# Network layer: convolution, gated recurrent heads, output projection and gated feed-forward

A Trainium2 kernel in Tile, and a series of changes to it. Each change is traced through the code, then its result is given.

The kernel runs one layer over 320 tokens held feature-major in blocks of 128, with the operands of `block_matmul` each split into a high and a low F32R part that are multiplied in three products. Weights stream through `wst` and `wsp` with three slots per tag, and `block_matmul` accumulates each output block in the PSUM tile it is given; the PSUM pools `ps_p`, `ps_t` and `ps_g` have 2, 2 and 4 slots. Side work such as some of the norms and the head tails runs as generator jobs, which `tick` advances between dense matmuls and queues behind the latest of them with `tc.issue_after(dense[0])`. The feed-forward half starts up blocks before the norm factor `rb2` exists, so their PSUM tiles wait until `up_block` multiplies them by it. Semaphores and slot releases come from the scheduler's dependency tracking.

## The inputs

The reference program's inputs, by name, type and shape:

~~~text
x_prompt: float32 [1, 256, 2048]
x_sample: float32 [1, 64, 2048]
state_conv: float32 [1, 1, 30, 1024]
state_qkv_conv: float32 [1, 1, 3, 3072]
state_gdn: float32 [1, 1, 8, 128, 128]
state_ffn_conv: float32 [1, 1, 2, 11264]
g_pre_mix: float32 [1, 2048]
w_in: float32 [1, 2048, 6160]
w_dw: float32 [1, 31, 1024]
b_dw: float32 [1, 1024]
gn_g: float32 [1, 1024]
gn_b: float32 [1, 1024]
w_sc: float32 [1, 4, 3072]
a_log: float32 [1, 8]
dt_bias: float32 [1, 8]
onorm_g: float32 [1, 128]
w_out: float32 [1, 2048, 2048]
g_post_mix: float32 [1, 2048]
g_pre_ffn: float32 [1, 2048]
w_up: float32 [1, 2048, 11264]
w_ffn_dw: float32 [1, 3, 11264]
b_ffn_dw: float32 [1, 11264]
w_down: float32 [1, 5632, 2048]
g_post_ffn: float32 [1, 2048]
~~~

## The kernel

This version passes the check below. Parts that the changes do not touch are left out, as marked.

~~~python
from contextlib import ExitStack
import numpy as np
import concourse.bass as bass
import concourse.tile as tile
from concourse import mybir
from concourse._compat import with_exitstack
F32 = mybir.dt.float32
F32R = mybir.dt.float32r
AF = mybir.ActivationFunctionType
ALU = mybir.AluOpType
AX = mybir.AxisListType
PSUM = bass.MemoryType.PSUM
DRAM = bass.MemoryType.DRAM
P = 128
D = 2048
KB = D // P
TP = 256
TS = 64
T = TP + TS
NH = 8
NFB = 44
NQ = 4
QB = NFB // NQ
EPS = 1e-6
HALF = 1024
NWARM = 12
GAP = 20
PRI_J = 1500
LAG_GATE = 60
LAG_CONV = 400
LAG_STAT = 120
LAG_HEAD = 60
LAG_PAIR = 30
LAG_BASE = 280
LAG_NORM = 60
LAG_WAIT = 12
LAG_DECAY = 30
PLAN = "c0 g h0 h1 c1 z0 c2 z1 h2 h3 z2 z3 c3 h4 h5 c4 z4 h6 h7 c5 z5 c6 z6 z7 c7"
PAR = {}
# ... lines 40 to 47 left out
NPAR = _o
NGV = 64
FPAR = {"w_f": (0, 88 * 3), "b_f": (88 * 3, 88), "s_ffn": (88 * 4, 88 * 2)}
NFP = 88 * 6
CST = {}
_o = 0
for _n, _w in (("ident", 128), ("tri", 128), ("strict", 128), ("ones", 128), ("m16", 128), ("m32", 128),
               ("tri2", 128), ("strict2", 128), ("half", 128)):
    CST[_n] = (_o, _w)
    _o += _w
NCST = _o
NCST1 = CST["tri2"][0]
K1 = 12
FIRST = (8, 0, 24, 16)
FIRST_V = 32
NFIRST = len(FIRST)
FW = NFIRST * P
KORDER = (0, 1, 2, 3, 4, 5, 8, 9, 10, 11, 12, 13, 6, 7, 14, 15)
S_ = 4
def chunk_constants():
    i = np.arange(P)
    c = np.zeros((P, NCST), np.float32)
    def put(name, m):
        o, w = CST[name]
        c[:, o:o + w] = m
    put("ident", np.eye(P))
    put("tri", i[:, None] <= i[None, :])
    put("strict", i[:, None] > i[None, :])
    put("ones", 1.0)
    same = i[:, None] // TS == i[None, :] // TS
    put("tri2", same & (i[:, None] <= i[None, :]))
    put("strict2", same & (i[:, None] > i[None, :]))
    put("half", 0.5)
    for name, b in (("m16", 16), ("m32", 32)):
        r, q = i[:, None] // b, i[None, :] // b
        put(name, (r % 2 == 0) & (q == r + 1))
    return c
@with_exitstack
def trunk_kernel(ctx, tc, ins, outs):
    nc = tc.nc
    V, S, G, PE = nc.vector, nc.scalar, nc.gpsimd, nc.tensor
    PRI_W = 600
    boost = [0]
    PRI_E = 3000
    dense = [None, 0]
    jobs = []
    def advance(job):
        with tc.issue_after(dense[0]), tc.high_priority(offset=PRI_J):
            try:
                wait, job[2], job[3] = next(job[1])
                job[0] = dense[1] + wait
            except StopIteration:
                jobs.remove(job)
    def start(gen, wait, g=0, t=0):
        job = [dense[1] + wait, gen, g, t]
        jobs.append(job)
        return job
    def finish(job):
        while any(j is job for j in jobs):
            advance(job)
    def tick(mm):
        dense[0] = mm.ins
        dense[1] += 1
        if dense[1] % GAP == 0:
            g = t = 0
            for job in sorted(jobs, key=lambda j: j[0]):
                if job[0] <= dense[1] and g + job[2] <= 4 and t + job[3] <= 2:
                    g += job[2]
                    t += job[3]
                    advance(job)
    const = ctx.enter_context(tc.tile_pool(name="const", bufs=1))
    wst = ctx.enter_context(tc.tile_pool(name="wst", bufs=3))
    wsp = ctx.enter_context(tc.tile_pool(name="wsp", bufs=3))
    act = ctx.enter_context(tc.tile_pool(name="act", bufs=1))
    small = ctx.enter_context(tc.tile_pool(name="small", bufs=2))
    ps_p = ctx.enter_context(tc.tile_pool(name="ps_p", bufs=2, space=PSUM))
    ps_t = ctx.enter_context(tc.tile_pool(name="ps_t", bufs=2, space=PSUM))
    ps_g = ctx.enter_context(tc.tile_pool(name="ps_g", bufs=4, space=PSUM))
    dram = ctx.enter_context(tc.tile_pool(name="dram", bufs=1, space=DRAM))
    par = const.tile([P, NPAR], F32, tag="par", name="par")
    cst = const.tile([P, NCST1], F32, tag="cst", name="cst")
    gpar = const.tile([P, 16], F32, tag="gpar", name="gpar")
    def pv(name, a=None, b=None):
        o, w = PAR[name]
        if a is None:
            return par[:, o:o + w]
        return par[:, o + a:o + (a + 1 if b is None else b)]
    def cv(name, n=P, m=P):
        o, _ = CST[name]
        return cst[0:n, o:o + m] if o < NCST1 else cst2[0:n, o - NCST1:o - NCST1 + m]
    pre = []
    ready = {}
    def load_dma(src):
        w = wst.tile([P, HALF], F32, tag="w", name="w")
        dst = w[:, 0:src.free_size()]
        if len(src.shape) == 3:
            dst = dst.rearrange("p (a f) -> p a f", a=src.shape[1])
        nc.sync.dma_start(dst, src)
        return w
    def split_w(w, width, pool=None):
        pool = pool or wsp
        hi = pool.tile([P, HALF], F32R, tag="whi", name="whi")
        lo = pool.tile([P, HALF], F32R, tag="wlo", name="wlo")
        S.copy(hi[:, 0:width], w[:, 0:width])
        V.tensor_tensor(lo[:, 0:width], w[:, 0:width], hi[:, 0:width].bitcast(F32), ALU.subtract)
        return hi, lo
    def load_split(src, width, pool=None):
        with tc.high_priority(offset=boost[0]):
            return split_w(load_dma(src), width, pool)
    def block_matmul(ps, src, rhs, nks, final=True):
        nk = sum(nks)
        k0 = 0
        for nk_part in nks:
            hi, lo = load_split(src[:, k0 * P:(k0 + nk_part) * P], nk_part * P)
            for j in range(nk_part):
                xh, xl = rhs(k0 + j)
                wh = hi[:, j * P:(j + 1) * P]
                tick(PE.matmul(ps, wh, xh, start=(k0 + j == 0), stop=False))
                tick(PE.matmul(ps, wh, xl, start=False, stop=False))
            for j in range(nk_part):
                xh, xl = rhs(k0 + j)
                tick(PE.matmul(ps, lo[:, j * P:(j + 1) * P], xh, start=False, stop=(final and k0 + j == nk - 1)))
            k0 += nk_part
    def split_act(hi, lo, x):
        S.copy(hi, x)
        V.tensor_tensor(lo, x, hi.bitcast(F32), ALU.subtract)
    nhalf = const.tile([P, 8], F32, tag="nhalf", name="nhalf")
    G.memset(nhalf, -0.5)
    wz = const.tile([P, 512], mybir.dt.bfloat16, tag="wz", name="wz")
    G.memset(wz, 0.0)
    warm = const.tile([P, 1], F32, tag="warm", name="warm")
    S.activation(warm, nhalf[:, 0:1], AF.Silu)
    def rstd(accs):
        pst = ps_g.tile([P, 512], F32, tag="g", name="pst")
        for i, a in enumerate(accs):
            for c, o in enumerate((0, 128, 192)):
                mm = PE.matmul(pst[:, c:c + 1], a[:, o:o + P], cv("ones", P, 1), start=(i == 0 and c == 0),
                          stop=(i == len(accs) - 1), skip_group_check=True)
        rr = small.tile([P, 3], F32, tag="rr", name="rr")
        V.tensor_scalar(rr, pst[:, 0:3], 1.0 / D, EPS, ALU.mult, ALU.add)
        G.tensor_tensor(rr, rr, nhalf[:, 0:3], ALU.pow)
        return rr, mm
    def rstd_rows(rr):
        psb = ps_g.tile([P, 512], F32, tag="g", name="psb")
        for c, (o, n) in enumerate(((0, 128), (128, 128), (256, 64))):
            mm = PE.matmul(psb[:, o:o + n], rr[:, c:c + 1].to_broadcast((P, P)), cv("ident")[:, P - n:P], start=True, stop=True)
        return psb[:, 0:T], mm
    def keep_warm(ps, n, after=None):
        with ExitStack() as e:
            if after is not None:
                e.enter_context(tc.issue_after(after.ins))
            for _ in range(n):
                PE.matmul(ps, wz[:, 0:P], wz, start=True, stop=True)
    hi_t = [act.tile([P, T], F32R, tag=f"hh{k}", name=f"hh{k}") for k in range(KB)]
    lo_t = [act.tile([P, T], F32R, tag=f"hl{k}", name=f"hl{k}") for k in range(KB)]
    rb = act.tile([P, T], F32, tag="rb", name="rb")
    b_hi, b_lo = [None] * KB, [None] * KB
    def split_mix(i, x):
        b_hi[i] = act.tile([P, T], F32R, tag=f"bh{i}", name=f"bh{i}")
        b_lo[i] = act.tile([P, T], F32R, tag=f"bl{i}", name=f"bl{i}")
        split_act(b_hi[i], b_lo[i], x)
    def hx(k):
        return hi_t[k], lo_t[k]
    def in_block(b, name):
        if b in ready:
            return ready.pop(b)
        ps = ps_p.tile([P, 512], F32, tag="p", name=name)
        block_matmul(ps[:, 0:T], ins["w_in"][b], hx, (8, 8))
        return ps
    def gate_products(wz):
        psba = ps_p.tile([P, 512], F32, tag="p", name="psba")
        for k in range(KB):
            tick(PE.matmul(psba[:, 0:T], wz[:, k, :], hi_t[k], start=(k == 0), stop=False))
            tick(PE.matmul(psba[:, 0:T], wz[:, k, :], lo_t[k], start=False, stop=(k == KB - 1)))
        return psba
    pa = ctx.enter_context(ExitStack())
    with tc.tile_pool(name="xp", bufs=1) as xp:
        xt = [xp.tile([P, 4, T], F32, tag=f"x{i}", name=f"xt{i}") for i in range(4)]
        wg = []
        def load_x(k0, k1):
            nc.sync.dma_start(xt[k0 // 4][:, k0 % 4:k0 % 4 + k1 - k0, :], ins["x"][:, k0:k1, :])
        def load_first(k0, k1):
            nc.sync.dma_start(wg[-1][:, (k0 % 2) * FW:(k0 % 2 + k1 - k0) * FW], ins["w_first"][:, k0 * FW:k1 * FW])
        with tc.high_priority():
            nc.scalar.dma_start(par[:, 0:NGV], ins["par"][:, 0:NGV])
            for k in range(0, KB, 2):
                wg.append(wst.tile([P, HALF], F32, tag="w", name="w"))
# ... lines 235 to 238 left out
            wba = xp.tile([P, KB, 16], F32, tag="wba", name="wba")
            nc.sync.dma_start(wba, ins["w_ba"])
        wbz = xp.tile([P, KB, P], F32R, tag="wbz", name="wbz")
# ... lines 242 to 245 left out
        psw = ps_g.tile([P, 512], F32, tag="g", name="psw")
        with tc.high_priority(offset=PRI_E):
            keep_warm(psw, NWARM)
            last = {}
            def then(eng, fn, *args, **kw):
                with ExitStack() as e:
                    if eng in last:
                        e.enter_context(tc.issue_after(last[eng].ins))
                    last[eng] = fn(*args, **kw)
            def split_part(hi, lo, w, o, n):
                then(S, S.copy, hi[:, o:o + n], w[:, o:o + n])
                then(V, V.tensor_tensor, lo[:, o:o + n], w[:, o:o + n], hi[:, o:o + n].bitcast(F32), ALU.subtract)
            ssum = xp.tile([P, 2, T], F32, tag="ssum", name="ssum")
            def squares(k):
                x = xt[k // 4][:, k % 4:k % 4 + 2, :]
                if k == 0:
                    then(S, S.activation, ssum, x, AF.Square)
                else:
                    sq = xp.tile([P, 2, T], F32, tag="sq", bufs=2, name="sq")
                    then(S, S.activation, sq, x, AF.Square)
                    then(V, V.tensor_tensor, ssum, ssum, sq, ALU.add)
            for k in range(KB):
# ... lines 268 to 271 left out
                if k % 2 == 0:
                    pre.append((wsp.tile([P, HALF], F32R, tag="whi", name="whi"), wsp.tile([P, HALF], F32R, tag="wlo", name="wlo")))
# ... lines 274 to 283 left out
        for i, b in enumerate(FIRST):
            pool = (ps_t, ps_g)[i // 2]
            ready[b] = pool.tile([P, 512], F32, tag=pool.name[-1], name="ps_first")
# ... lines 287 to 299 left out
        def first_norm():
            rr, _ = rstd([ssum[:, 0, :], ssum[:, 1, :]])
            yield 36, 1, 0
            S.copy(rb, rstd_rows(rr)[0])
# ... lines 304 to 308 left out
    cb = pa.enter_context(tc.tile_pool(name="cb", bufs=2, reuse_waits="tile"))
    gd = pa.enter_context(tc.tile_pool(name="gd", bufs=2, reuse_waits="tile"))
    gate = {}
    cst2 = act.tile([P, NCST - NCST1], F32, tag="bl7", name="cst2")
    nc.sync.dma_start(cst2, ins["cst"][:, NCST1:NCST])
    def gates():
        baT = cb.tile([32, 3, P], F32, tag="un", bufs=1, name="baT").rearrange("p c f -> p (c f)")
        V.tensor_tensor(baT[:, 0:T], psba[0:32, 0:T], rb[0:32, :], ALU.mult)
        V.tensor_tensor(baT[:, T:T + TS], psba[0:32, TP:T], rb[0:32, TP:T], ALU.mult)
        ba = const.tile([P, 3, 16], F32, tag="ba", name="ba")
        yield LAG_WAIT, 0, 1
        pst = ps_t.tile([P, 512], F32, tag="t", name="pst_ba")
# ... lines 321 to 325 left out
        beta = const.tile([P, 3, NH], F32, tag="beta", name="beta")
        S.activation(beta, ba[:, :, 0:8], AF.Sigmoid)
        gt = const.tile([P, 3, NH], F32, tag="gt", name="gt")
        dtb = gpar[:, 8:16].unsqueeze(1).to_broadcast((P, 3, NH))
        ax = small.tile([P, 3, NH], F32, tag="ax", bufs=1, name="ax")
        V.tensor_tensor(ax, ba[:, :, 8:16], dtb, ALU.add)
        na = small.tile([P, 3, NH], F32, tag="na", bufs=1, name="na")
        V.scalar_tensor_tensor(na, ax, -1.0, ax, ALU.mult, ALU.min)
        ex = small.tile([P, 3, NH], F32, tag="ex", bufs=1, name="ex")
        S.activation(ex, na, AF.Exp)
        ea = small.tile([P, NH], F32, tag="ea", bufs=1, name="ea")
        S.activation(ea, gpar[:, 0:8], AF.Exp)
        sden = small.tile([P, 3, NH], F32, tag="sden", bufs=1, name="sden")
        V.tensor_scalar(sden, ex, 2.0, None, ALU.add)
        V.reciprocal(sden, sden)
        V.tensor_tensor(sden, sden, ex, ALU.mult)
        s2 = small.tile([P, 3, NH], F32, tag="s2", bufs=1, name="s2")
        V.tensor_tensor(s2, sden, sden, ALU.mult)
        pl = small.tile([P, 3, NH], F32, tag="pl", bufs=1, name="pl")
# ... lines 345 to 348 left out
        V.scalar_tensor_tensor(pl, ax, 0.0, pl, ALU.max, ALU.add)
        V.scalar_tensor_tensor(gt, pl, -1.0, ea.unsqueeze(1).to_broadcast((P, 3, NH)), ALU.mult, ALU.mult)
        eG = const.tile([P, 3, NH], F32, tag="eG", name="eG")
        neG = const.tile([P, 3, NH], F32, tag="neG", name="neG")
        kdec = const.tile([P, 3, NH], F32, tag="kdec", name="kdec")
        eGl = const.tile([P, 3, NH], F32, tag="eGl", name="eGl")
        E = [act.tile([P, T], F32, tag=f"bh{8 + h}", name=f"E{h}") for h in range(NH)]
        yield LAG_GATE, 1, 0
        psg = ps_g.tile([P, 512], F32, tag="g", name="psg")
        pg = psg[:, 0:72].rearrange("p (c f) -> p c f", c=3)
        for j, pair_ in enumerate((("tri", "tri2"), ("strict", "strict2"), ("ones", "half"))):
            PE.matmul(pg[:, 0:2, j * 8:(j + 1) * 8], cv(pair_[0]), gt[:, 0:2, :], start=True, stop=True)
            PE.matmul(pg[:, 2, j * 8:(j + 1) * 8], cv(pair_[1]), gt[:, 2, :], start=True, stop=True)
        for j, t in enumerate((eG, kdec, eGl)):
            S.activation(t, pg[:, :, j * 8:(j + 1) * 8], AF.Exp)
# ... lines 364 to 366 left out
        for c, h0, w in ((0, 0, 4), (1, 0, 4), (2, 0, 8), (0, 4, 4), (1, 4, 4)):
            rg = gd.tile([P, 512], F32, tag="wtp", name="rg")
            eg = gd.tile([P, 512], F32, tag="wtp", name="eg")
            n = 512 // w
            if c < 2:
                rg3, mask = rg.rearrange("p (h i) -> p h i", i=n), cv("tri").unsqueeze(1).to_broadcast((P, w, n))
                g3 = gt[:, c, h0:h0 + w].unsqueeze(2).to_broadcast((P, w, n))
            else:
                rg3 = rg.rearrange("p (a b i) -> p a b i", b=2, i=n)
                mask = cv("tri2").rearrange("p (b i) -> p b i", b=2).unsqueeze(1).to_broadcast((P, 4, 2, n))
                g3 = gt[:, c, :].rearrange("p (a b) -> p a b", b=2).unsqueeze(3).to_broadcast((P, 4, 2, n))
            V.tensor_tensor(rg3, mask, g3, ALU.mult)
            yield LAG_DECAY, 1, 0
            psd = ps_g.tile([P, 512], F32, tag="g", name="psd")
            PE.matmul(psd, cv("strict"), rg, start=True, stop=True)
            S.activation(eg, psd, AF.Exp)
            for j in range(w):
                m = cv("tri") if c < 2 else cv("tri2")[:, (j % 2) * n:(j % 2 + 1) * n]
                G.tensor_tensor(E[h0 + j][:, c * P:c * P + n], eg[:, j * n:(j + 1) * n], m, ALU.mult)
        gate.update(beta=beta, eG=eG, neG=neG, kdec=kdec, eGl=eGl, E=E)
    nqkv = const.tile([P, 24, 2, 3], F32, tag="nqkv", name="nqkv")
    ubufs = [cb.tile([P, 380], F32, tag=f"ub{i}", bufs=1, name=f"ub{i}") for i in range(3)]
    for u in ubufs:
        G.memset(u[:, 0:30], 0.0)
    def conv_block(b):
        psg_ = in_block(8 + b, "psgate")
        ub = ubufs[b % 3]
        with tc.high_priority(offset=PRI_E):
            sg = cb.tile([P, T], F32, tag="sg", name="sg")
# ... lines 396 to 398 left out
        psv = in_block(b, "psv")
        with tc.high_priority(offset=PRI_E):
            G.tensor_copy(ub[:, 286:316], pv("s_conv", b * 30, (b + 1) * 30))
            V.tensor_tensor(ub[:, 30:286], psv[:, 0:TP], sg[:, 0:TP], ALU.mult)
# ... lines 403 to 405 left out
        cvt = cb.tile([P, 350], F32, tag="cvt", name="cvt")
# ... lines 407 to 410 left out
    def conv_tail(b, cvt):
        pt = ps_t.tile([P, 512], F32, tag="t", name="pt_c")
        st = cb.tile([P, 3, 6], F32, tag="bst", name="bst")
        gv = cb.tile([P, 3, 2], F32, tag="gvar", name="gvar")
# ... lines 415 to 419 left out
        rs = cb.tile([P, 3], F32, tag="grs", name="grs")
        G.tensor_scalar(rs, gv[:, :, 1], EPS, None, ALU.add)
        G.tensor_tensor(rs, rs, nhalf[:, 0:3], ALU.pow)
        nm = cb.tile([P, 3], F32, tag="gnm", name="gnm")
        V.scalar_tensor_tensor(nm, gv[:, :, 0], -1.0, rs, ALU.mult, ALU.mult)
        un = cb.tile([P, 3, P], F32, tag="un", bufs=1, name="un")
# ... lines 426 to 428 left out
        pt2 = ps_t.tile([P, 512], F32, tag="t", name="pt_c2")
        for c, o in ((2, 192), (1, 128), (0, 0)):
            PE.transpose(pt2[:, o:o + P], un[:, c, :], cv("ident"))
        af = cb.tile([P, T], F32, tag="t320", bufs=2, name="af")
        S.activation(af, pt2[:, 0:T], AF.Silu, scale=pv("gn_g", b), bias=pv("gn_b", b))
        split_mix(b, af)
    qbufs = [cb.tile([P, 326], F32, tag=f"qb{i}", bufs=1, name=f"qb{i}") for i in range(2)]
    for u in qbufs:
        G.memset(u[:, 0:3], 0.0)
    NS = 2
    ssqs = [const.tile([P, 2, S_ + 1], F32, tag=f"ssq{i}", name=f"ssq{i}") for i in range(2)]
    kdss = [gd.tile([P, 2, P], F32, tag=f"kds{i}", bufs=1, name=f"kds{i}") for i in range(2)]
    for t in kdss:
        G.memset(t, 0.0)
    NI = S_ + 1
    SCR = 128 * 128 + 128
    nscr = [dram.tile([NI, SCR], F32, tag=f"nsp{i}", name=f"nsp{i}") for i in range(2)]
    wscr = [dram.tile([2 * NI, SCR], F32, tag=f"wsp{i}", name=f"wsp{i}") for i in range(2)]
    zt = wst.tile([P, HALF], F32, tag="w", name="zt")
# ... lines 448 to 452 left out
    def qkv_block(b, dst, dsts, i):
        psq = in_block(16 + b, "psq")
        qb = qbufs[i % 2]
        with tc.high_priority(offset=PRI_E):
# ... lines 457 to 461 left out
            cq = cb.tile([P, 323], F32, tag="cq", name="cq")
# ... lines 463 to 467 left out
    def gdn_pre(h, st):
        s = h % NS
        if s == 0:
            st["kqs"] = gd.tile([P, 2, P], F32, tag="kqs", name="kqs")
            st["vts"] = gd.tile([P, P], F32, tag="vts", bufs=1, name="vts")
        kq = gd.tile([P, 2, TP], F32, tag="kq", bufs=4, name="kq")
        vT = gd.tile([P, TP], F32, tag="vT", bufs=1, name="vT")
        cols = slice(s * TS, (s + 1) * TS)
        qkv_block(8 + h, kq[:, 0, :], st["kqs"][:, 0, cols], h)
        qkv_block(h, kq[:, 1, :], st["kqs"][:, 1, cols], h + 1)
        qkv_block(16 + h, vT, st["vts"][:, cols], h)
        return kq, vT
    def gdn_tail(h, st, kq, vT):
# ... lines 481 to 483 left out
        if s == 0:
            st["kd"] = gd.tile([P, S_, P], F32, tag="kd", name="kd")
            st["vh"] = gd.tile([P, NI, P], F32, tag="vh", name="vh")
            st["at"] = gd.tile([P, NI, P], F32, tag="at", name="at")
            st["sc"] = gd.tile([P, 6, NI], F32, tag="sc", name="sc")
            st["np"] = gd.tile([P, NI, P], F32, tag="np", name="np")
# ... lines 490 to 494 left out
        tkq = ps_t.tile([P, 512], F32, tag="t", name="tkq")
        tv = ps_g.tile([P, 512], F32, tag="g", name="tv")
        tk, tq, tvs = ([p[:, o + c * P:o + (c + 1) * P] for c in range(2)] for p, o in ((tkq, 0), (tkq, 256), (tv, 0)))
        if s:
            tv2 = ps_g.tile([P, 512], F32, tag="g", name="tv2")
# ... lines 500 to 512 left out
        tq6 = gd.tile([P, 2, 3], F32, tag="tq6", name="tq6")[:, :, 0:nch]
# ... lines 514 to 531 left out
        pk = ps_g.tile([P, 512], F32, tag="g", name="pk")
# ... lines 533 to 535 left out
        if s:
            pks = ps_g.tile([P, 512], F32, tag="g", name="pks")
            PE.matmul(pks[:, 0:256].rearrange("p (a b) -> p a b", a=2), kqs[:, 0, :], kqs, start=True, stop=True)
        E = gate["E"]
# ... lines 540 to 548 left out
    def blocks(scr, n):
        nb = n // 16
        return scr.rearrange("a (b x) -> (a b) x", b=nb)[:, 0:16 * n] \
            .rearrange("a (r i) -> a r i", i=n)[:, :, 0:16]
    def base_inverse(bt, st):
# ... lines 554 to 556 left out
        dn_t = gd.tile([nb, 272], F32, tag="dn", bufs=1, name="dn")
        wi_t = gd.tile([nb, 272], F32, tag="wi", bufs=1, name="wi")
        tmp_t = gd.tile([nb, 512], F32, tag="tmp", bufs=1, name="tmp")
# ... lines 560 to 582 left out
        wtp = gd.tile([P, 2, NI, P], F32, tag="wtp", name="wtp")
        nc.sync.dma_start(wtp.rearrange("p a b f -> p (a b) f"), wscr[i][:, 0:16384].rearrange("a (p f) -> p a f", f=128))
        st["w"] = wtp
    zs = gd.tile([P, NI, P], F32, tag="zs", bufs=1, name="zs")
    def halves(x, w, i):
        return x.rearrange("p a (b e w) -> p a b e w", e=2, w=w)[:, :, :, i, :]
    def levels(st):
        N, W, TT = st["np"], st["w"][:, 0, :, :], st["w"][:, 1, :, :]
        for name, w in (("m16", 16), ("m32", 32)):
            nm = gd.tile([P, NI, P], F32, tag="nm", bufs=1, name="nm")
# ... lines 593 to 595 left out
            def out(name):
                return ps_g.tile([P, 512], F32, tag="g", name=name)[:, 0:NI * 64].rearrange("p (a b w) -> p a b w", a=NI, w=w)
# ... lines 598 to 611 left out
        pz = ps_g.tile([P, 512], F32, tag="g", name="pz")[:, 0:256].rearrange("p (a f) -> p a f", a=S_)
# ... lines 613 to 616 left out
        px = ps_g.tile([P, 512], F32, tag="g", name="px")[0:64, 0:256].rearrange("p (a f) -> p a f", a=S_)
# ... lines 618 to 620 left out
    def post(i, st):
# ... lines 622 to 626 left out
        def pair_tile(tag, n=2):
            return gd.tile([P, n, P], F32, tag=tag, bufs=1, name=tag)
        def bank(name, n):
            return ps_g.tile([P, 512], F32, tag="g", name=name)[:, 0:n * P].rearrange("p (a f) -> p a f", a=n)
# ... lines 631 to 633 left out
        so = gd.tile([P, NI], F32, tag="so", name="so")
        def square(a, junk):
            S.activation(junk, ot[:, a, :], AF.Square, accum_out=so[:, a:a + 1])
        def new_values(c, rhs):
            p = bank("pvn", 2)
            vn = pair_tile("vn")
            for s in range(2):
                PE.matmul(p[:, s, :], W[:, 2 * s + c, :], rhs[s], start=True, stop=True)
            for s in range(2):
                S.activation(vn[:, s, :], p[:, s, :], AF.Identity, scale=cc[:, 2 * s + c:2 * s + c + 1])
            return vn
        def outputs(c, vn):
            p = bank("po", 4)
            for s in range(2):
                PE.matmul(p[:, 2 + s, :], kd[:, 2 * s + c, :], vn[:, s, :], start=True, stop=True)
            for s in range(2):
                PE.matmul(p[:, s, :], at[:, 2 * s + c, :], vn[:, s, :], start=True, stop=True)
            return p
# ... lines 652 to 702 left out
        t1 = gd.tile([P, NI], F32, tag="t1", name="t1")
# ... lines 704 to 713 left out
        for s in range(2):
            pt = ps_t.tile([P, 512], F32, tag="t", name="pt_o")
# ... lines 716 to 718 left out
            zo = cb.tile([P, T], F32, tag="t320", bufs=2, name="zo")
# ... lines 720 to 722 left out
    def z_block(h):
        psz = ps_p.tile([P, 512], F32, tag="p", name="psz")
        block_matmul(psz[:, 0:T], ins["w_in"][40 + h], hx, (8, 8))
        zT[h] = act.tile([P, T], F32, tag=f"bl{8 + h}", name=f"zT{h}")
        with tc.high_priority(offset=PRI_E):
            V.tensor_tensor(zT[h], psz[:, 0:T], rb, ALU.mult)
            S.activation(zT[h], zT[h], AF.Silu)
    def pair(i, st):
        while any(s not in st for s in range(NS)):
            yield GAP, 0, 0
        base_inverse(i, st)
        yield LAG_BASE, 1, 0
        yield from levels(st)
        while i and any(j is pairs[i - 1] for j in jobs):
            yield GAP, 2, 0
        yield LAG_WAIT, 2, 0
        yield from post(i, st)
    plan = PLAN.split()
    tails, convs, pairs = {}, {}, {}
    for step in plan:
# ... lines 743 to 750 left out
        elif kind == "h":
# ... lines 752 to 756 left out
            tails[i] = start(gdn_tail(i, st, *gdn_pre(i, st)), LAG_HEAD, 1 + 2 * (i % NS), 1)
        else:
            z_block(i)
    for i in range(6):
        finish(convs[i])
    for i in range(3):
        finish(pairs[i])
    nc.sync.dma_start(outs["qkv"], nqkv)
    def bx(k):
        return b_hi[KORDER[k]], b_lo[KORDER[k]]
    m = []
    for n in range(KB - 1):
        psm = ps_p.tile([P, 512], F32, tag="p", name="psm")
        block_matmul(psm[:, 0:T], ins["w_out1"][n], bx, (6, 6))
        m.append(act.tile([P, T], F32, tag=f"hl{n}", name=f"m{n}"))
        with tc.high_priority(offset=PRI_E):
            S.copy(m[n], psm[:, 0:T])
    while jobs:
        advance(jobs[0])
    pa.close()
    pb = ctx.enter_context(ExitStack())
    res = pb.enter_context(tc.tile_pool(name="res", bufs=1, reuse_waits="tile"))
    fb = pb.enter_context(tc.tile_pool(name="fb", bufs=2, reuse_waits="tile"))
    x1 = res.tile([P, KB, T], F32, tag="x1", name="x1")
    fpar = res.tile([P, NFP], F32, tag="fpar", name="fpar")
    nffn = res.tile([P, 88, 2, 2], F32, tag="nffn", name="nffn")
    nc.sync.dma_start(x1, ins["x"])
    nc.sync.dma_start(fpar, ins["fpar"])
    acc = None
    def fv(name, a, b=None):
        o, _ = FPAR[name]
        return fpar[:, o + a:o + (a + 1 if b is None else b)]
    def square_acc(k, x):
        nonlocal acc
        if k == 0:
            acc = fb.tile([P, T], F32, tag="acc", name="acc")
            S.activation(acc, x, AF.Square)
            return acc
        sq = fb.tile([P, T], F32, tag="sq", name="sq")
        S.activation(sq, x, AF.Square)
        if k < KB - 1:
            V.tensor_tensor(acc, acc, sq, ALU.add)
        return sq
    ug = tc.tile_pool(name="ug", bufs=2, reuse_waits="tile")
    ugp = ug.__enter__()
    up_src = ins["w_up"][0:4].rearrange("a p f -> p a f")
    def up_weights(kk, pool=None):
        return load_split(up_src[:, :, kk * 256:(kk + 1) * 256], HALF, pool)
    upw = []
    nk2 = KB - K1
    for n0 in range(0, KB, 2):
        hi, lo = load_split(ins["w_out2"][n0:n0 + 2].rearrange("a p f -> p a f"), HALF)
        if n0 in (4, 8):
            upw.append(up_weights(len(upw), ugp))
        for n in (n0, n0 + 1):
            whole = n == KB - 1
            psm = ps_p.tile([P, 512], F32, tag="p", name="psm2")
            if whole:
                block_matmul(psm[:, 0:T], ins["w_out1"][n], bx, (6, 6), False)
            for j in range(nk2):
                xh, xl = bx(K1 + j)
                o = ((n - n0) * nk2 + j) * P
                PE.matmul(psm[:, 0:T], hi[:, o:o + P], xh, start=(j == 0 and not whole), stop=False)
                PE.matmul(psm[:, 0:T], hi[:, o:o + P], xl, start=False, stop=False)
                PE.matmul(psm[:, 0:T], lo[:, o:o + P], xh, start=False, stop=(j == nk2 - 1))
            with tc.high_priority(offset=PRI_E):
                if whole:
                    m.append(act.tile([P, T], F32, tag=f"hl{n}", name=f"m{n}"))
                    src = psm[:, 0:T]
                else:
                    V.tensor_tensor(m[n], m[n], psm[:, 0:T], ALU.add)
                    src = m[n]
                last = square_acc(n, src)
                held = S.activation(m[n], src, AF.Identity, scale=pv("g2", n)).ins
    boost[0] = 0
    rb2 = act.tile([P, T], F32, tag="rb", name="rb2")
    hi2, lo2 = [], []
    with tc.high_priority(offset=PRI_E):
        psw = ps_p.tile([P, 512], F32, tag="p", name="psw")
        rr, mm = rstd([acc, last])
        keep_warm(psw, 5, mm)
        rb1, mm = rstd_rows(rr)
        keep_warm(psw, 10, mm)
        with tc.issue_after(held):
            upw.append(up_weights(2))
        for k in range(KB):
            if k % 2 == 1 and 3 <= k < 13:
                upw.append(up_weights(len(upw)))
            V.tensor_tensor(m[k], m[k], rb1, ALU.mult)
            V.tensor_tensor(x1[:, k, :], x1[:, k, :], m[k], ALU.add)
            g = pv("g3", k)
            hi2.append(act.tile([P, T], F32R, tag=f"hh{k}", name=f"hi2_{k}"))
            lo2.append(act.tile([P, T], F32R, tag=f"hl{k}", name=f"lo2_{k}"))
            S.activation(hi2[k], x1[:, k, :], AF.Identity, scale=g)
            V.scalar_tensor_tensor(lo2[k], x1[:, k, :], g, hi2[k].bitcast(F32), ALU.mult, ALU.subtract)
    def hx2(k):
        return hi2[k], lo2[k]
    fbufs = [fb.tile([P, 324], F32, tag=f"fbuf{i}", bufs=1, name=f"fbuf{i}") for i in range(4)]
    for u in fbufs:
        G.memset(u[:, 0:2], 0.0)
    def up_group():
        pss = [ps_t.tile([P, 512], F32, tag="t", name="psu") for _ in range(2)]
        pss += [ps_g.tile([P, 512], F32, tag="g", name="psu") for _ in range(2)]
        for kk in range(KB // 2):
            hi, lo = upw[kk]
            for part, wt in (("h", hi), ("l", lo)):
                for i in range(4):
                    for j in range(2):
                        k = kk * 2 + j
                        xh, xl = hx2(k)
                        w = wt[:, i * 256 + j * P:i * 256 + (j + 1) * P]
                        PE.matmul(pss[i][:, 0:T], w, xh, start=(k == 0 and part == "h"),
                                  stop=(k == KB - 1 and part == "l"))
                        if part == "h":
                            PE.matmul(pss[i][:, 0:T], w, xl, start=False, stop=False)
        return {0: pss[0], NFB: pss[1], 1: pss[2], NFB + 1: pss[3]}
    first = up_group()
    ug.__exit__(None, None, None)
    yp = pb.enter_context(tc.tile_pool(name="yp", bufs=1, reuse_waits="tile"))
    y = yp.tile([P, KB, T], F32, tag="y", name="y")
    with tc.high_priority(offset=60):
        for k in range(KB):
            last = square_acc(k, x1[:, k, :])
    def second_norm():
        rr, _ = rstd([acc, last])
        yield 24, 1, 0
        S.copy(rb2, rstd_rows(rr)[0])
    boost[0] = PRI_W
    job = start(second_norm(), 48, 1)
    for b in (2, NFB + 2):
        first[b] = ps_p.tile([P, 512], F32, tag="p", name="psu")
        block_matmul(first[b][:, 0:T], ins["w_up"][2 * (b % NFB) + b // NFB], hx2, (8, 8))
    finish(job)
    def up_block(b, buf, out):
        if b in first:
            psu = first[b]
        else:
            psu = ps_p.tile([P, 512], F32, tag="p", name="psu")
            block_matmul(psu[:, 0:T], ins["w_up"][2 * (b % NFB) + b // NFB], hx2, (8, 8))
        with tc.high_priority(offset=PRI_E):
            G.tensor_copy(buf[:, 258:260], fv("s_ffn", b * 2, b * 2 + 2))
            V.tensor_tensor(buf[:, 2:258], psu[:, 0:TP], rb2[:, 0:TP], ALU.mult)
            V.tensor_tensor(buf[:, 260:324], psu[:, TP:T], rb2[:, TP:T], ALU.mult)
        G.tensor_copy(nffn[:, b, 0, :], buf[:, 256:258])
        G.tensor_copy(nffn[:, b, 1, :], buf[:, 322:324])
        S.activation(out, buf[:, 0:322], AF.Identity, scale=fv("w_f", b * 3), bias=fv("b_f", b))
        for t in range(1, 3):
            V.scalar_tensor_tensor(out, buf[:, t:t + 322], fv("w_f", b * 3 + t), out, ALU.mult, ALU.add)
    fin = {}
    def residual(k, pool):
        fin[k] = pool.tile([P, 512], F32, tag=pool.name[-1], name="fin")
        PE.matmul(fin[k][:, 0:T], cv("ident"), x1[:, k, :], start=True, stop=False)
    it = 0
    for q in range(NQ):
        gh = [act.tile([P, T], F32R, tag=f"bh{j}", name=f"gh{j}") for j in range(QB)]
        gl = [act.tile([P, T], F32R, tag=f"bl{j}", name=f"gl{j}") for j in range(QB)]
        for j in range(QB):
            b = q * QB + j
            cg = fb.tile([P, 322], F32, tag="cg", name="cg")
            cu = fb.tile([P, 322], F32, tag="cu", name="cu")
# ... lines 917 to 920 left out
            gg = fb.tile([P, T], F32, tag="gg", name="gg")
# ... lines 922 to 924 left out
        def gx(k):
            return gh[k], gl[k]
        for n in range(KB):
            if q == NQ - 1 and n == KB - 2:
                for k in (1, 3, 5, 7):
                    residual(k, ps_t if k < 4 else ps_g)
            psd = ps_p.tile([P, 512], F32, tag="p", name="psdn")
            block_matmul(psd[:, 0:T], ins["w_down"][q, n], gx, (6, 5))
            with tc.high_priority(offset=PRI_E):
                if q == 0:
                    S.copy(y[:, n, :], psd[:, 0:T])
                else:
                    V.tensor_tensor(y[:, n, :], y[:, n, :], psd[:, 0:T], ALU.add)
                if q == NQ - 1:
                    last = square_acc(n, y[:, n, :])
                    S.activation(y[:, n, :], y[:, n, :], AF.Identity, scale=pv("g4", n))
    nc.sync.dma_start(outs["ffn"], nffn)
    psw = ps_p.tile([P, 512], F32, tag="p", name="psw")
    rr, mm = rstd([acc, last])
    keep_warm(psw, 6, mm)
    rb3, mm = rstd_rows(rr)
    keep_warm(psw, 3, mm)
    for k in range(KB):
        V.tensor_tensor(y[:, k, :], y[:, k, :], rb3, ALU.mult)
        if k % 2:
            if k >= 9:
                with tc.issue_after(mm.ins):
                    residual(k, ps_t if k < 13 else ps_p)
            PE.matmul(fin[k][:, 0:T], cv("ident"), y[:, k, :], start=False, stop=True)
            S.copy(y[:, k, :], fin[k][:, 0:T])
        else:
            (V if k in (0, KB - 2) else G).tensor_tensor(y[:, k, :], y[:, k, :], x1[:, k, :], ALU.add)
        if k % 2 or k == 0:
            k0 = k if k < 2 else k - 1
            nc.sync.dma_start(outs["y"][:, k0:k + 1, :], y[:, k0:k + 1, :])
    pb.close()
def pack(inputs):
    f = {k: np.asarray(v) for k, v in inputs.items()}
    def fm(a):
        a = a.reshape(-1, a.shape[-1])
        r, c = a.shape
        return a.reshape(r, c // P, P).transpose(2, 1, 0).reshape(P, -1)
    def wtile(w, n):
        return np.ascontiguousarray(w.reshape(KB, P, n, P).transpose(2, 1, 0, 3)).reshape(n, P, KB * P)
    x = np.concatenate([f["x_prompt"][0], f["x_sample"][0]], axis=0)
    w_in = f["w_in"][0]
    w_in_t = wtile(w_in[:, :6144], 48)
    w_out = wtile(f["w_out"][0].reshape(KB, P, D)[list(KORDER)].reshape(D, D), 16)
    par = np.concatenate([
        fm(f["g_pre_mix"]), fm(f["g_post_mix"]), fm(f["g_pre_ffn"]), fm(f["g_post_ffn"]),
        fm(f["w_dw"][0]), fm(f["b_dw"]), fm(f["gn_g"]), fm(f["gn_b"]),
        fm(f["w_sc"][0]), fm(f["onorm_g"]), fm(f["state_conv"][0, 0]), fm(f["state_qkv_conv"][0, 0]),
    ], axis=1)
    fpar = np.concatenate([fm(f["w_ffn_dw"][0]), fm(f["b_ffn_dw"]), fm(f["state_ffn_conv"][0, 0])], axis=1)
    return {
        "x": np.ascontiguousarray(x.reshape(T, KB, P).transpose(2, 1, 0)),
        "par": np.ascontiguousarray(par),
        "fpar": np.ascontiguousarray(fpar),
        "cst": chunk_constants(),
        "a_log": f["a_log"].reshape(1, 8),
        "dt_bias": f["dt_bias"].reshape(1, 8),
        "w_ba": np.ascontiguousarray(w_in[:, 6144:].reshape(KB, P, 16).transpose(1, 0, 2)),
        "w_in": w_in_t,
        "w_first": np.ascontiguousarray(
            w_in_t[list(FIRST)].reshape(NFIRST, P, KB, P).transpose(1, 2, 0, 3)).reshape(P, KB * FW),
        "w_out1": np.ascontiguousarray(w_out[:, :, :K1 * P]),
        "w_out2": np.ascontiguousarray(w_out[:, :, K1 * P:]),
        "w_up": np.ascontiguousarray(
            wtile(f["w_up"][0], 2 * NFB).reshape(2, NFB, P, KB * P).transpose(1, 0, 2, 3)).reshape(2 * NFB, P, KB * P),
        "w_down": np.ascontiguousarray(
            f["w_down"][0].reshape(NQ, QB, P, KB, P).transpose(0, 3, 2, 1, 4)).reshape(NQ, KB, P, QB * P),
        "s_gdn": np.ascontiguousarray(f["state_gdn"][0, 0]),
    }
OUTS = {
# ... lines 999 to 1005 left out
def unpack(r):
    y = r["y"].transpose(2, 1, 0).reshape(T, D)
    def st(a, i):
        a = a[:, :, i, :].transpose(2, 1, 0)
        return np.ascontiguousarray(a.reshape(1, 1, a.shape[0], -1))
    return (
        np.ascontiguousarray(y[:TP])[None], np.ascontiguousarray(y[TP:])[None],
        st(r["conv"], 0), st(r["qkv"], 0), r["gdn_p"][None, None], st(r["ffn"], 0),
        st(r["conv"], 1), st(r["qkv"], 1), r["gdn_s"][None, None], st(r["ffn"], 1),
    )
def kernel(**inputs):
    import concourse.bacc as bacc
    from concourse.bass_utils import run_bass_kernel_spmd
    arrays = pack(inputs)
    nc = bacc.Bacc("TRN2", target_bir_lowering=False, num_devices=1)
    ins = {k: nc.dram_tensor(f"in_{k}", v.shape, mybir.dt.from_np(v.dtype), kind="ExternalInput").ap()
           for k, v in arrays.items()}
    outs = {k: nc.dram_tensor(f"out_{k}", s, F32, kind="ExternalOutput").ap() for k, s in OUTS.items()}
    with tile.TileContext(nc) as tc:
        trunk_kernel(tc, ins, outs)
    r = run_bass_kernel_spmd(nc, [{f"in_{k}": v for k, v in arrays.items()}], core_ids=[0])
    return unpack({k: r.results[0][f"out_{k}"] for k in OUTS})
~~~

## The check

Each version is built for the chip and then run in the instruction-level simulator with its race detector on. The run must end, and the outputs must be finite and agree with the reference within bounds. A version can fail by a data race (a PSUM bank conflict among them), a semaphore race, a deadlock, NaN or inf, wrong values, a read of memory that it has not written, or a refusal by the build. The simulator fills memory that was never written with NaN and refuses most reads of bytes that still belong to an earlier tile. Tile gives a tile its slot at its first write; tiles of one tag take their slots in the order in which the code first writes them, while other ready work may be reordered; a deadlock over slots is found when the kernel is built.

## Change 1, to the kernel above

~~~diff
--- before.py
+++ after.py
@@ -177,18 +177,22 @@
     G.memset(wz, 0.0)
     warm = const.tile([P, 1], F32, tag="warm", name="warm")
     S.activation(warm, nhalf[:, 0:1], AF.Silu)
-    def rstd(accs):
-        pst = ps_g.tile([P, 512], F32, tag="g", name="pst")
+    def rstd(accs, pool=None, between=None):
+        pool = pool or ps_g
+        pst = pool.tile([P, 512], F32, tag=pool.name[-1], name="pst")
         for i, a in enumerate(accs):
             for c, o in enumerate((0, 128, 192)):
                 mm = PE.matmul(pst[:, c:c + 1], a[:, o:o + P], cv("ones", P, 1), start=(i == 0 and c == 0),
                           stop=(i == len(accs) - 1), skip_group_check=True)
+            if between is not None:
+                between(i, mm)
         rr = small.tile([P, 3], F32, tag="rr", name="rr")
         V.tensor_scalar(rr, pst[:, 0:3], 1.0 / D, EPS, ALU.mult, ALU.add)
         G.tensor_tensor(rr, rr, nhalf[:, 0:3], ALU.pow)
         return rr, mm
-    def rstd_rows(rr):
-        psb = ps_g.tile([P, 512], F32, tag="g", name="psb")
+    def rstd_rows(rr, pool=None):
+        pool = pool or ps_g
+        psb = pool.tile([P, 512], F32, tag=pool.name[-1], name="psb")
         for c, (o, n) in enumerate(((0, 128), (128, 128), (256, 64))):
             mm = PE.matmul(psb[:, o:o + n], rr[:, c:c + 1].to_broadcast((P, P)), cv("ident")[:, P - n:P], start=True, stop=True)
         return psb[:, 0:T], mm
@@ -786,7 +790,7 @@
     def fv(name, a, b=None):
         o, _ = FPAR[name]
         return fpar[:, o + a:o + (a + 1 if b is None else b)]
-    def square_acc(k, x):
+    def square_acc(k, x, whole=False):
         nonlocal acc
         if k == 0:
             acc = fb.tile([P, T], F32, tag="acc", name="acc")
@@ -794,7 +798,7 @@
             return acc
         sq = fb.tile([P, T], F32, tag="sq", name="sq")
         S.activation(sq, x, AF.Square)
-        if k < KB - 1:
+        if whole or k < KB - 1:
             V.tensor_tensor(acc, acc, sq, ALU.add)
         return sq
     ug = tc.tile_pool(name="ug", bufs=2, reuse_waits="tile")
@@ -842,8 +846,11 @@
         for k in range(KB):
             if k % 2 == 1 and 3 <= k < 13:
                 upw.append(up_weights(len(upw)))
-            V.tensor_tensor(m[k], m[k], rb1, ALU.mult)
-            V.tensor_tensor(x1[:, k, :], x1[:, k, :], m[k], ALU.add)
+            with ExitStack() as e:
+                if 0 < k < 4:
+                    e.enter_context(tc.issue_after(added))
+                V.tensor_tensor(m[k], m[k], rb1, ALU.mult)
+            added = V.tensor_tensor(x1[:, k, :], x1[:, k, :], m[k], ALU.add).ins
             g = pv("g3", k)
             hi2.append(act.tile([P, T], F32R, tag=f"hh{k}", name=f"hi2_{k}"))
             lo2.append(act.tile([P, T], F32R, tag=f"hl{k}", name=f"lo2_{k}"))
@@ -855,8 +862,8 @@
     for u in fbufs:
         G.memset(u[:, 0:2], 0.0)
     def up_group():
-        pss = [ps_t.tile([P, 512], F32, tag="t", name="psu") for _ in range(2)]
-        pss += [ps_g.tile([P, 512], F32, tag="g", name="psu") for _ in range(2)]
+        pss = [ps_p.tile([P, 512], F32, tag="p", name="psu") for _ in range(2)]
+        pss += [ps_t.tile([P, 512], F32, tag="t", name="psu") for _ in range(2)]
         for kk in range(KB // 2):
             hi, lo = upw[kk]
             for part, wt in (("h", hi), ("l", lo)):
@@ -876,15 +883,15 @@
     y = yp.tile([P, KB, T], F32, tag="y", name="y")
     with tc.high_priority(offset=60):
         for k in range(KB):
-            last = square_acc(k, x1[:, k, :])
+            square_acc(k, x1[:, k, :], True)
     def second_norm():
-        rr, _ = rstd([acc, last])
-        yield 24, 1, 0
+        rr, _ = rstd([acc])
+        yield 12, 1, 0
         S.copy(rb2, rstd_rows(rr)[0])
     boost[0] = PRI_W
-    job = start(second_norm(), 48, 1)
+    job = start(second_norm(), 68, 1)
     for b in (2, NFB + 2):
-        first[b] = ps_p.tile([P, 512], F32, tag="p", name="psu")
+        first[b] = ps_g.tile([P, 512], F32, tag="g", name="psu")
         block_matmul(first[b][:, 0:T], ins["w_up"][2 * (b % NFB) + b // NFB], hx2, (8, 8))
     finish(job)
     def up_block(b, buf, out):
@@ -903,9 +910,9 @@
         for t in range(1, 3):
             V.scalar_tensor_tensor(out, buf[:, t:t + 322], fv("w_f", b * 3 + t), out, ALU.mult, ALU.add)
     fin = {}
-    def residual(k, pool):
+    def residual(k, pool, alone=False):
         fin[k] = pool.tile([P, 512], F32, tag=pool.name[-1], name="fin")
-        PE.matmul(fin[k][:, 0:T], cv("ident"), x1[:, k, :], start=True, stop=False)
+        PE.matmul(fin[k][:, 0:T], cv("ident"), x1[:, k, :], start=True, stop=alone)
     it = 0
     for q in range(NQ):
         gh = [act.tile([P, T], F32R, tag=f"bh{j}", name=f"gh{j}") for j in range(QB)]
~~~

The change gives rstd and rstd_rows optional pool and hook arguments, adds every square into acc for the second norm, orders the early x1 additions, and moves up_group and the next two up blocks to other PSUM pools. Two things are to be checked: whether ps_p, ps_t and ps_g have slots for all tiles held until rb2 exists, and whether acc holds all sixteen squares when rstd([acc]) reads it.

`up_group` takes two tiles with `tag="p"` and two with `tag="t"`, filling `ps_p` (`bufs=2`) and `ps_t` (`bufs=2`). `up_block` frees them by multiplying with `rb2`. Until then four more tiles are first written, all from `ps_g`: `first[2]`, `first[NFB + 2]`, and `second_norm`'s `pst` and `psb`, whose calls pass no pool and reach `pool = pool or ps_g`. The preceding norm gave up its `ps_g` tiles at `V.tensor_scalar` and at the last product with `rb1`, none of which needs `rb2`, and the earlier `psm` and `psw` tiles of `ps_p` do not need it either. Two plus two tiles fit `bufs=4`, so the matmuls that `issue_after(dense[0])` puts in front of the norm can run, and `rb2` gets written.

`square_acc(0, ...)` writes the first square straight into `acc`. For k = 1 to 15 the call passes `True`, so `if whole or k < KB - 1:` adds `sq` every time: 1 + 15 = 16 squares. `rstd([acc])` is traced after these adds and reads the tile they write, so it depends on the last one. With one entry, `stop=(i == len(accs) - 1)` is true for all three columns at i = 0.

Verdict: it passes the check.

Result: the version passed the check.

## Change 2, on top of change 1

~~~diff
--- before.py
+++ after.py
@@ -932,9 +932,6 @@
         def gx(k):
             return gh[k], gl[k]
         for n in range(KB):
-            if q == NQ - 1 and n == KB - 2:
-                for k in (1, 3, 5, 7):
-                    residual(k, ps_t if k < 4 else ps_g)
             psd = ps_p.tile([P, 512], F32, tag="p", name="psdn")
             block_matmul(psd[:, 0:T], ins["w_down"][q, n], gx, (6, 5))
             with tc.high_priority(offset=PRI_E):
@@ -946,24 +943,33 @@
                     last = square_acc(n, y[:, n, :])
                     S.activation(y[:, n, :], y[:, n, :], AF.Identity, scale=pv("g4", n))
     nc.sync.dma_start(outs["ffn"], nffn)
-    psw = ps_p.tile([P, 512], F32, tag="p", name="psw")
-    rr, mm = rstd([acc, last])
-    keep_warm(psw, 6, mm)
-    rb3, mm = rstd_rows(rr)
-    keep_warm(psw, 3, mm)
-    for k in range(KB):
-        V.tensor_tensor(y[:, k, :], y[:, k, :], rb3, ALU.mult)
-        if k % 2:
-            if k >= 9:
-                with tc.issue_after(mm.ins):
-                    residual(k, ps_t if k < 13 else ps_p)
-            PE.matmul(fin[k][:, 0:T], cv("ident"), y[:, k, :], start=False, stop=True)
-            S.copy(y[:, k, :], fin[k][:, 0:T])
-        else:
-            (V if k in (0, KB - 2) else G).tensor_tensor(y[:, k, :], y[:, k, :], x1[:, k, :], ALU.add)
-        if k % 2 or k == 0:
-            k0 = k if k < 2 else k - 1
-            nc.sync.dma_start(outs["y"][:, k0:k + 1, :], y[:, k0:k + 1, :])
+    NPE = 7
+    banks = [(ps_t, 0), (ps_t, 1), (ps_g, 2), (ps_g, 3), (ps_g, 4), (ps_g, 5)]
+    def residuals(n, mm):
+        with tc.issue_after(mm.ins):
+            for _ in range(n):
+                pool, k = banks.pop(0)
+                residual(k, pool)
+    rr, mm = rstd([acc, last], ps_p, lambda i, mm: residuals(1 + i, mm))
+    rb3, mm = rstd_rows(rr, ps_p)
+    residuals(3, mm)
+    def out(k):
+        nc.sync.dma_start(outs["y"][:, k:k + 2, :], y[:, k:k + 2, :])
+    for k, n in ((8, 2), (0, 1), (1, 1), (10, 2), (2, 2), (12, 2), (4, 2), (14, 2), (6, 2)):
+        yy = y[:, k:k + n, :]
+        V.tensor_tensor(yy, yy, rb3.unsqueeze(1).to_broadcast((P, n, T)), ALU.mult)
+        if k > NPE:
+            G.tensor_tensor(yy, yy, x1[:, k:k + n, :], ALU.add)
+        for kk in range(k, min(k + n, NPE + 1)):
+            if kk not in fin:
+                residual(kk, ps_t, kk == NPE)
+            if kk == NPE:
+                V.tensor_tensor(y[:, kk, :], y[:, kk, :], fin[kk][:, 0:T], ALU.add)
+            else:
+                PE.matmul(fin[kk][:, 0:T], cv("ident"), y[:, kk, :], start=False, stop=True)
+                S.copy(y[:, kk, :], fin[kk][:, 0:T])
+        if k:
+            out(k + n - 2)
     pb.close()
 def pack(inputs):
     f = {k: np.asarray(v) for k, v in inputs.items()}
~~~

The change rewrites the tail: residual matmuls fill six banks around the final norm, its two PSUM tiles come from ps_p, and y is finished in a new block order. Two things are to be checked: whether every residual tile, those of blocks 6 and 7 included, gets a ps_t or ps_g slot, and whether each y block is scaled, summed with x1 and stored exactly once.

`banks` holds two `ps_t` and four `ps_g` entries, matching `bufs=2` and `bufs=4`. The hook in `rstd` pops 1 and then 2, and `residuals(3, mm)` pops 3, so `fin[0]` to `fin[5]` fill both pools while `pst` and `psb` use the two `ps_p` slots. The tiles that `ps_t` and `ps_g` held before, those in `first` and of `second_norm`, need nothing from the tail to be read and released. Blocks 6 and 7 are not in `fin` and ask `ps_t` for a third and fourth tile. Blocks 0 and 1 come earlier in the list, and `S.copy(y[:, kk, :], fin[kk][:, 0:T])` ends the use of `fin[0]` and `fin[1]` without needing block 6 or 7. Both slots therefore come back.

The list covers 8–9, 0, 1, 10–11, 2–3, 12–13, 4–5, 14–15 and 6–7: sixteen blocks, one product with `rb3` each. Blocks 8 to 15 get `x1` from `G.tensor_tensor`. In 0 to 6 the identity matmul adds `y` onto the `x1` in `fin[kk]`; 7 gets a closed residual and one `V.tensor_tensor`. `out(k + n - 2)` skips only k = 0 and stores pairs 8, 0, 10, 2, 12, 4, 14, 6, each once.

Verdict: it passes the check.

Result: the version passed the check.

## Change 3, on top of change 2

~~~diff
--- before.py
+++ after.py
@@ -862,8 +862,8 @@
     for u in fbufs:
         G.memset(u[:, 0:2], 0.0)
     def up_group():
-        pss = [ps_p.tile([P, 512], F32, tag="p", name="psu") for _ in range(2)]
-        pss += [ps_t.tile([P, 512], F32, tag="t", name="psu") for _ in range(2)]
+        pss = [ps_t.tile([P, 512], F32, tag="t", name="psu") for _ in range(2)]
+        pss += [ps_g.tile([P, 512], F32, tag="g", name="psu") for _ in range(2)]
         for kk in range(KB // 2):
             hi, lo = upw[kk]
             for part, wt in (("h", hi), ("l", lo)):
~~~

The change takes up_group's four psu tiles from ps_t and ps_g in place of ps_p and ps_t. Two things are to be checked: whether pst and psb of second_norm can get ps_g slots while the psu tiles of up_group and of first[2] and first[NFB + 2] are held, and whether earlier holders of ps_t and ps_g slots release them before up_group writes.

`up_group` first writes two tiles with `tag="g"`, for blocks 1 and `NFB + 1`. `first[2]` and `first[NFB + 2]` come from the same pool; `block_matmul` ticks 48 times per block, so the second is first written at tick 49. `start(second_norm(), 68, 1)` holds the norm until tick 68 or later, so its `pst` is the fifth tile of that tag, and `ps_g` has `bufs=4`. The four holders leave when `up_block` multiplies `psu` by `rb2`. `rb2` is written by `S.copy(rb2, rstd_rows(rr)[0])`, and `rr` is computed from `pst`. So `pst` waits for a slot that only `rb2` can free, and `rb2` waits for `pst`.

The earlier `ps_g` holders are not the obstacle: the previous norm's `pst` ends at `V.tensor_scalar` and its `psb` at the sixteenth product with `rb1`, and neither reads a `psu` tile. `ps_t` lends `up_group` two tiles, as many as in the version it starts from. Later up blocks fill the two `ps_p` slots and wait for `rb2` too, which stalls the weight tiles behind them. The build finds the deadlock.

Verdict: it deadlocks.

Result: the version deadlocked.

~~~text
DeadlockException: Deadlock detected!
Tile pst_7050 (needed by I-7051, InstMatmult from kernel.py::185) is waiting for a slot of tag 'g' of pool 'ps_g' (bufs=4); all of that tag's slots are held by psu_6716, psu_6717, psu_6962, psu_7023.
Tile whi_7440 (needed by I-7442, InstTensorCopy from kernel.py::151) is waiting for a slot of tag 'whi' (without tag= or offset=, a tile's tag is its name) of pool 'wsp' (bufs=3); all of that tag's slots are held by whi_7341, whi_7371, whi_7410.
Tile psu_7338 (needed by I-7345, InstMatmult from kernel.py::165) is waiting for a slot of tag 'p' of pool 'ps_p' (bufs=2); all of that tag's slots are held by psu_7192, psu_7261.
[cut]
~~~

## Change 4, to the kernel above

~~~diff
--- before.py
+++ after.py
@@ -855,8 +855,8 @@
     for u in fbufs:
         G.memset(u[:, 0:2], 0.0)
     def up_group():
-        pss = [ps_t.tile([P, 512], F32, tag="t", name="psu") for _ in range(2)]
-        pss += [ps_g.tile([P, 512], F32, tag="g", name="psu") for _ in range(2)]
+        pss = [ps_p.tile([P, 512], F32, tag="p", name="psu") for _ in range(2)]
+        pss += [ps_t.tile([P, 512], F32, tag="t", name="psu") for _ in range(2)]
         for kk in range(KB // 2):
             hi, lo = upw[kk]
             for part, wt in (("h", hi), ("l", lo)):
~~~

The change takes up_group's four psu tiles from ps_p and ps_t in place of ps_t and ps_g. Two things are to be checked: whether ps_p has slots for first[2] and first[NFB + 2] while up_group's tiles wait for up_block, and whether second_norm can write rb2 without depending on a matmul that itself waits for one of those slots.

`up_group` first writes two tiles with `tag="p"`, for blocks 0 and `NFB`, and `ps_p` has `bufs=2`. The next tile of that tag is `first[2]`, then `first[NFB + 2]`. Both slots stay taken until `up_block` runs `V.tensor_tensor(buf[:, 2:258], psu[:, 0:TP], rb2[:, 0:TP], ALU.mult)` and its sibling, which read `rb2`. Before `rb2` exists there are zero free slots for two tiles.

`second_norm` has its data, since `acc` and `last` need only `x1`, and `ps_g` has room for `pst` and `psb`. But `advance` traces it under `tc.issue_after(dense[0])`. The job's wait is 48 and each `block_matmul` ticks 3 × 16 = 48 times, so `dense[0]` is the last matmul of `first[2]` or one of `first[NFB + 2]`. The circle closes: `pst` stands behind that matmul, the matmul needs a `ps_p` slot, the slot needs `rb2`, and `rb2` needs `pst`. The other two `psu` tiles fill `ps_t` and are freed by the same kind of read, so `fin[1]`, next in that tag, is stuck as well, and the build refuses the kernel.

Verdict: it deadlocks.

Result: the version deadlocked.

~~~text
DeadlockException: Deadlock detected!
Tile fin_16213 (needed by I-16214, InstMatmult from kernel.py::908) is waiting for a slot of tag 't' of pool 'ps_t' (bufs=2); all of that tag's slots are held by psu_6716, psu_6717.
Tile psu_6961 (needed by I-6968, InstMatmult from kernel.py::165) is waiting for a slot of tag 'p' of pool 'ps_p' (bufs=2); all of that tag's slots are held by psu_6714, psu_6715.
Tile whi_7065 (needed by I-7067, InstTensorCopy from kernel.py::151) is waiting for a slot of tag 'whi' (without tag= or offset=, a tile's tag is its name) of pool 'wsp' (bufs=3); all of that tag's slots are held by whi_6964, whi_6994, whi_7035.
[cut]
~~~
